# A change to a kernel

A Trainium2 kernel in Tile for eight cores. Each change is traced through the code before it is run; then its result is given, and at the end why.

## The inputs

From the reference program:

~~~python
D_MODEL = 1024
BATCH = 1
SEQ = 512
DEPTH = 1
GDN_HEADS = 8
GDN_HEAD_DIM = 64
GDN_WIDTH = GDN_HEADS * GDN_HEAD_DIM
GDN_CONV = 4
GDN_CHUNK = 64
RWKV_HEADS = 8
RWKV_HEAD_DIM = 64
RWKV_WIDTH = RWKV_HEADS * RWKV_HEAD_DIM
DECAY_LORA = 64
ICLR_LORA = 64
GATE_LORA = 160
RWKV_COLS = 3 * RWKV_WIDTH + DECAY_LORA + ICLR_LORA + GATE_LORA
IN_SIZES = (3 * GDN_WIDTH, GDN_WIDTH, GDN_HEADS, GDN_HEADS, RWKV_COLS, D_MODEL, D_MODEL)
D_IN = 3 * GDN_WIDTH + GDN_WIDTH + 2 * GDN_HEADS + RWKV_COLS + 2 * D_MODEL
D_FF = 2816
FFN_CONV = 3
NORM_EPS = 1e-6
LNX_EPS = 64e-5
kernel_name = "hybrid_gdn_rwkv7_convglu_adaln"
_first_inputs = setup_float32
_narrow_inputs = setup_float32
~~~

The reference program's inputs, by name, type and shape, before any split over the cores:

~~~text
x: bfloat16 [1, 512, 1024]
c: bfloat16 [1, 1024]
w_ada: bfloat16 [1, 1024, 6144]
b_ada: bfloat16 [1, 6144]
norm1_w: bfloat16 [1, 1024]
w_in: bfloat16 [1, 1024, 5936]
conv_gdn: bfloat16 [1, 4, 1536]
a_log: bfloat16 [1, 8]
dt_bias: bfloat16 [1, 8]
onorm_gdn: bfloat16 [1, 64]
w_branch_gdn: bfloat16 [1, 512, 1024]
mu_rwkv: bfloat16 [1, 1824]
w0: bfloat16 [1, 512]
w2: bfloat16 [1, 64, 512]
a0: bfloat16 [1, 512]
a2: bfloat16 [1, 64, 512]
g2: bfloat16 [1, 160, 512]
k_k: bfloat16 [1, 512]
k_a: bfloat16 [1, 512]
r_k: bfloat16 [1, 8, 64]
lnx_w: bfloat16 [1, 512]
lnx_b: bfloat16 [1, 512]
w_branch_rwkv: bfloat16 [1, 512, 1024]
w_out: bfloat16 [1, 1024, 1024]
norm2_w: bfloat16 [1, 1024]
w_ffn_in: bfloat16 [1, 1024, 5632]
conv_ffn: bfloat16 [1, 3, 2816]
w_ffn_out: bfloat16 [1, 2816, 1024]
norm_f_w: bfloat16 [1024]
~~~

## The kernel

This version passes the check below. Parts that the changes do not touch are left out, as marked.

~~~python
import math
import numpy as np
import ml_dtypes
import concourse.bass as bass
from concourse import mybir
BF = mybir.dt.bfloat16
F32 = mybir.dt.float32
U16 = mybir.dt.uint16
I32 = mybir.dt.int32
ACT = mybir.ActivationFunctionType
ALU = mybir.AluOpType
GROUPS = [list(range(8))]
CORES = ("core_a", "core_b", "hbm")
T = 512
D = 1024
NEG = -1.0e30
def input_shard_spec():
    return {
        "c": (None, CORES),
        "w_ada": (None, CORES, None),
        "k_k": (None, CORES),
        "k_a": (None, CORES),
        "r_k": (None, CORES, None),
        "lnx_w": (None, CORES),
        "lnx_b": (None, CORES),
        "conv_ffn": (None, None, CORES),
        "w_ffn_out": (None, CORES, None),
    }
def _constants():
    cols = {}
    parts = []
    at = [0]
    def add(name, m):
        a = np.zeros((128, m.shape[1]), np.float32)
        a[: m.shape[0]] = m
        cols[name] = (at[0], m.shape[1])
        at[0] += m.shape[1]
        parts.append(a)
# ... lines 39 to 45 left out
    U = (s[:, None] <= s[None, :]).astype(np.float32)
# ... lines 47 to 62 left out
BANK = dict(
# ... lines 64 to 70 left out
def kernel(tc, ins, outs):
    nc = tc.nc
    ctab_np, ccols = _constants()
    ctab = nc.inline_tensor(ctab_np, name="ctab")
    NCC = ctab_np.shape[1]
    with tc.manual_schedule():
        _body(tc, nc, ins, outs, ctab, ccols, NCC)
def _body(tc, nc, ins, outs, ctab, ccols, NCC):
    mult, add, sub, mx = ALU.mult, ALU.add, ALU.subtract, ALU.max
    V, A, P, PE = nc.vector, nc.scalar, nc.gpsimd, nc.tensor
    with tc.sbuf_pool(name="sb", bufs=1) as sb, tc.psum_pool(name="ps", bufs=1) as pp:
        def st(shape, dt, name, tag=None):
            return sb.tile(shape, dt, name=name, tag=tag or name)
        def ps(name, dt=F32, cols=512, bank=None):
            return pp.tile([128, cols], dt, name=name, tag="bank%d" % (BANK[name] if bank is None else bank))
        nrs = [0]
        def rsqrt(x, scale, eps, p, n):
            nrs[0] += 1
            xe = st([p, n], F32, "rs_x%d" % nrs[0])
            y = st([p, n], F32, "rs_y%d" % nrs[0])
            t = st([p, n], F32, "rs_t%d" % nrs[0])
            V.tensor_scalar(xe[:], x, scale, eps, mult, add)
            V.tensor_scalar(y[:].bitcast(I32), xe[:].bitcast(I32), -0.5, float(0x5F3759DF), mult, add)
            for _ in range(2):
                V.tensor_tensor(t[:], y[:], y[:], mult)
                V.scalar_tensor_tensor(t[:], t[:], -0.5, xe[:], mult, mult)
                V.scalar_tensor_tensor(y[:], t[:], 1.5, y[:], add, mult)
            return y
        def mm(out, lhsT, rhs, start=True, stop=True):
            PE.matmul(out, lhsT, rhs, start=start, stop=stop, skip_group_check=True)
        wz = st([128, 512], BF, "wz")
# ... lines 102 to 106 left out
        NCA = ccols["U"][0]
        NCB = ccols["mt1"][0]
# ... lines 109 to 114 left out
        def C(name, p0=0, p1=128):
            o, n = ccols[name]
            return cst[p0:p1, o : o + n]
# ... lines 118 to 127 left out
        w_in = ins["w_in"]
        def wload(dst, c0, n, dyn, eng=nc.sync):
            src = w_in[0, :, bass.ds(pid * dyn + c0, n)] if dyn else w_in[0, :, c0 : c0 + n]
            eng.dma_start(out=dst, in_=src.rearrange("(k p) c -> p k c", p=128))
        WL = st([128, 8, 384], BF, "WL")
# ... lines 133 to 140 left out
        Wall = st([128, 8, 4, 128], BF, "Wall")
# ... lines 142 to 149 left out
        g2a = st([128, 64], BF, "g2a")
        g2b = st([32, 64], BF, "g2b")
# ... lines 152 to 178 left out
        def block(name, top, bot, n=128):
            t = st([128, n], BF, name)
            V.memset(t[:], 0.0)
            V.memset(t[0:64, 0:64], top)
            if bot:
                V.memset(t[64:128, 64:128], bot)
            return t
# ... lines 186 to 194 left out
        RX = st([128, 8, 7, 64], BF, "RX")
        RXs = st([128, 8, 7, 64], BF, "RXs", "RXs")
        MS = st([128, 8, 4], F32, "MS")
        MSs = st([128, 8, 4], F32, "MSs")
        V.memset(RXs[64:128, :, 3, 0:1], 1.0)
        V.memset(MSs[:, :, 2], 1.0)
        V.memset(MSs[64:128, :, 0], 1.0)
        V.memset(MSs[64:128, :, 1], -1.0)
        P.memset(tts[0][64:128, :], 0.0)
        vr2 = st([4, 128], BF, "vr2")
        V.memset(vr2[:], 0.0)
        cfr = st([9, 128], BF, "cfr")
        V.memset(cfr[:], 0.0)
        mod_p = st([128, 48], F32, "mod_p")
        mod_g0 = st([128, 8, 16], F32, "mod_g0")
        mod_g1 = st([128, 8, 32], F32, "mod_g1")
        hT = [st([128, 2, 65], BF, "hT%d" % i) for i in range(4)]
        Hk = [st([128, 8, 2, 64], BF, "Hk%d" % i) for i in range(4)]
        LRr = st([128, 8, 2, 64], BF, "LRr")
        G = st([128, 8, 64], BF, "G")
        gts = [st([128, 8, 64], BF, "gts%d" % i) for i in range(2)]
        gtr = [st([128, 8, 64], BF, "gtr%d" % i) for i in range(2)]
        Os = st([128, 8, 64], BF, "Os")
        Or = st([128, 8, 64], BF, "Or")
        h2s = [st([128, 2, 64], BF, "h2s%d" % i) for i in range(4)]
        phf = st([128, 128], F32, "phf")
        fr = [st([128, 8, 64], BF, "fr%d" % j) for j in range(8)]
        ofs = st([128, 512], BF, "ofs")
        ofr = st([128, 8, 512], BF, "ofr")
        shared = [mod_g0, mod_g1, MS, LRr, Or, ofr] + gtr + Hk + fr
        with tc.collective(replica_groups=GROUPS, shared_outs=[t[:] for t in shared] + [RX[0:64, :, 1:3], RX[64:128, :, 2:7]], sems=30) as cc:
            nsem = [0]
            def send(dst, src, **kw):
                s = cc.sems[nsem[0]]
                nsem[0] += 1
                inc = cc.remote_dma_broadcast_einops(dst, src, remote_sem=s, **kw)
                cc.wait_inc(s, inc, acquire=[dst])
            def warm(n, cols=512, bank=5):
                pwz = ps("pwz", bank=bank)
                for _ in range(n):
                    mm(pwz[:, 0:cols], wz[:, 0:128], wz[:, 0:cols])
            def sl(c):
                return slice(64 * c, 64 * c + 64)
            h3 = lambda t: t.rearrange("p (h t) -> p h t", h=8)
            c3 = lambda t: t[:].rearrange("p (c d) -> p c d", c=8)
            HV = [(0, 64), (64, 128)]
            warm(8, bank=0)
            ss = st([65, 2], F32, "ss")
            junk = st([65, 2, 512], BF, "junk", "RH")
            A.activation(junk[:, 0, :], xl[:, 0:512], ACT.Square, accum_out=ss[:, 0:1])
            V.scalar_tensor_tensor(junk[:, 1, :], xl[:, 512:1024], 1.0, xl[:, 512:1024], mult, mult, accum_out=ss[:, 1:2])
            pm = ps("pm")
            for j in range(16):
                mm(pm[:, j : j + 1], wada0[:, 128 * j : 128 * j + 128], cond[:])
            warm(6, bank=2)
            A.activation(mod_p[:, 0:16], pm[:, 0:16], ACT.Copy, scale=0.5)
            send(mod_g0[:], mod_p[:, 0:16], repeat="R p f -> S p R f")
            nc.gpsimd.dma_start(out=wlr[0:64, :], in_=ins["w2"][0, :, :])
            nc.gpsimd.dma_start(out=wlr[64:128, :], in_=ins["a2"][0, :, :])
            nc.gpsimd.dma_start(out=wrow[:], in_=ins["w0"][:, :])
            P.memset(RX[0:64, :, 3:5, :], 1.0)
            P.memset(tts[1][64:128, :], 1.0)
            P.memset(tts[2][64:128, :], 1.0)
            A.copy(WL[0:1, 0, 0:1], mod_p[0:1, 0:1])
            nc.scalar.dma_start(out=adt[:, 0, :], in_=ins["a_log"][:, :].to_broadcast([64, 8]))
            nc.scalar.dma_start(out=adt[:, 1, :], in_=ins["dt_bias"][:, :].to_broadcast([64, 8]))
            A.preload_act_table_set("natural_log_exp_and_others")
            wload(WL[:, :, 0:288], 2064 + 1536, 288, 0)
            nc.sync.dma_start(
                out=vr[0:12, 0:64],
                in_=ins["conv_gdn"][0, :, :].rearrange("j (g c) -> g j c", g=3)[:, :, bass.ds(pid * 64, 64)],
            )
            nc.sync.dma_start(
                out=vr[0:12:4, 64:128],
                in_=mu[0, 0:1536].rearrange("(g c) -> g c", g=3)[:, bass.ds(pid * 64, 64)],
            )
            nc.sync.dma_start(out=pmask[:], in_=ctab[:, bass.ds(pid + ccols["first"][0], 1)])
            sst = st([65, 1], F32, "sst")
            V.tensor_tensor(sst[:], ss[:, 0:1], ss[:, 1:2], add)
# ... lines 274 to 277 left out
            PE.transpose(pdr[:, 0:67], drow[:], C("ident", 0, 67)[:, 0:67])
            dcol = st([128, 67], F32, "dcol")
            V.tensor_copy(dcol[:], pdr[:, 0:67])
            pt = [ps("pt%d" % i) for i in range(4)]
            for k in range(8):
# ... lines 283 to 286 left out
            warm(2, bank=0)
            def modsum(dst, g, n, bias):
                V.tensor_reduce(dst, g[:].rearrange("p r f -> p f r"), mybir.AxisListType.X, add)
                V.tensor_tensor(dst, dst, bias, add)
# ... lines 291 to 319 left out
            def lora(i0, i1):
                for k in range(8):
                    for i in range(i0, i1):
                        mm(plo[:, 65 * i : 65 * i + 65], WL[:, k, 128 * i : 128 * i + 128], hT[k // 2][:, k % 2, :], start=(k == 0 and i == 0), stop=(k == 7))
# ... lines 324 to 346 left out
            def mix(i0, i1):
                n = i1 - i0
                V.tensor_tensor(lt[:, i0:i1], plo3[:, i0:i1, 0:64], dcol[:, 64 + i0 : 64 + i1].unsqueeze(2).to_broadcast([128, n, 64]), mult)
                V.tensor_tensor(lu[:, i0:i1], plo3[:, i0:i1, 1:65], mixw[:, i0:i1].unsqueeze(2).to_broadcast([128, n, 64]), mult)
                V.tensor_scalar(lt[:, i0:i1, 0], lt[:, i0:i1, 0], pmk[:], None, mult)
                V.tensor_tensor(lu[:, i0:i1], lu[:, i0:i1], lt[:, i0:i1], add)
            mix(0, 1)
            def sigm(dst, src, bias):
                A.activation(dst, src, ACT.Exp, scale=-1.0)
                A.activation(dst, dst, ACT.Ln, scale=2.0**-64, bias=tiny[0 : dst.shape[0]])
                A.activation(dst, dst, ACT.Exp, scale=-1.0, bias=bias)
            LR = st([128, 1, 64], BF, "LR")
            lth = st([128, 2, 64], F32, "lth")
            LRG = st([128, 2, 64], BF, "LRG")
# ... lines 361 to 385 left out
            def proj(p, W, n, k0, k1):
                for k in range(k0, k1):
                    mm(p[0:n, :].rearrange("p (r t) -> p r t", r=8), W[:, k, 0:n], Hk[k // 2][:, :, k % 2, :], start=(k == 0), stop=(k == 7))
            def conv4(raw, g, q, j0=0, j1=4):
                for j in range(j0, j1):
                    mm(q[:], dg[:, 4 * g + j, :], raw[:, j : j + T], start=(j == 0), stop=(j == 3))
                return q
            p2 = ps("p2")
            proj(p2, W2, 128, 0, 2)
            proj(p2, W2, 128, 2, 4)
            warm(1, 128, bank=4)
            proj(p2, W2, 128, 4, 8)
            pza = ps("pza")
            mm(pza[0:64, :], ones64[0:1], wrow[:], start=True, stop=False)
            mm(h3(pza[64:128, :]), C("I64", 64, 128), vcb[64:128, 18:26].unsqueeze(2).to_broadcast([64, 8, 64]), start=True, stop=False)
            for h in range(8):
                mm(pza[64:128, sl(h)], wlr[64:128, sl(h)], LR[64:128, 0, :], start=False, stop=(h == 7))
            mm(pza[0:64, :], LR[0:64, 0, :], wlr[0:64, :], start=False)
            pcl = ps("pcl")
            mm(pcl[0:64, 0:8], C("SL", 0, 64), gb[:], start=True, stop=False)
            mm(pcl[0:64, 0:8], C("I64", 0, 64), lb[:], start=False)
            mm(pcl[0:64, 8:16], C("U", 0, 64), gb[:], start=False)
            zf = st([128, T], F32, "zf", "ri2")
            A.activation(zf[:], pza[:], ACT.Tanh, scale=0.5)
            for i in range(8, 12):
                P.tensor_scalar(dg[:, i, :], ident, taps[:, i : i + 1], None, mult)
            V.tensor_copy(raws[0][:, 3 : T + 3], p2[:])
            V.tensor_scalar(RXs[:, :, 6, :], h3(zf[:]), 1.0, lwc[:], add, mult)
            kc = conv4(raws[0], 1, ps("kc"))
            e1p = ps("e1p")
            mm(h3(e1p[0:64, :]), ones64[0:64], gU[:])
            for h in range(8):
                mm(e1p[64:128, sl(h)], RXs[0:64, h, 6, :], C("U", 0, 64))
            pmd = ps("pmd")
            mm(h3(pmd[0:64, :]), C("I64", 0, 64), C("mbig", 0, 64).unsqueeze(1).to_broadcast([64, 8, 64]), start=True, stop=False)
            mm(h3(pmd[0:64, :]), C("UN", 0, 64), gb[:].unsqueeze(2).to_broadcast([64, 8, 64]), start=False, stop=False)
            mm(h3(pmd[0:64, :]), C("I64", 0, 64), lb[:].unsqueeze(2).to_broadcast([64, 8, 64]), start=False, stop=False)
            mm(h3(pmd[0:64, :]), ones64[0:64], gU[:], start=False)
            A.activation(tts[0][0:64, :], kc[0:64, :], ACT.Tanh, scale=0.5)
            V.tensor_copy(cf[64:128, 0:1], vc[64:128, 16:17])
# ... lines 426 to 432 left out
            V.tensor_tensor(sq2[:], sk[:], sk[:], mult)
            A.activation(RXs[:, :, 2, :], h3(e1p[:]), ACT.Exp)
            A.activation(RXs[64:128, :, 5, :], h3(e1p[64:128, :]), ACT.Exp, scale=-1.0, bias=lnh[64:128])
            V.tensor_copy(RXs[64:128, :, 3, 1:64], RXs[64:128, :, 2, 0:63])
            V.tensor_tensor(RXs[64:128, :, 4, :], RXs[64:128, :, 6, :], RXs[64:128, :, 5, :], mult)
            send(RX[64:128, :, 2:7], RXs[64:128, :, 2:7], rearrange="R p S i f -> S p R i f")
            A.activation(RXs[0:64, :, 1, :], h3(pmd[0:64, :]), ACT.Exp)
            send(RX[0:64, :, 1:3], RXs[0:64, :, 1:3], rearrange="R p S i f -> S p R i f")
            A.preload_act_table_set("natural_log_exp_and_others")
            H = {}
            def pe_g(i):
                if i == 0:
                    H["pg"] = ps("pg")
                    mm(h3(H["pg"][64:128, :]), g2a[:], LRr[:, :, 0, :], start=True, stop=False)
                else:
                    mm(h3(H["pg"][64:128, :]), g2b[:], LRr[0:32, :, 1, :], start=False)
            WG = st([128, 8, 256], BF, "WG")
            P.tensor_copy(WG[0:1, 0, 0:1], RXs[0:1, 0, 1, 0:1])
            wload(WG[:, :, 0:128], 3888, 128, 128)
            wload(WG[:, :, 128:256], 4912, 128, 128)
            p1 = ps("p1")
            proj(p1, W1, 128, 0, 5)
            pn2 = ps("pn2")
            mm(pn2[:], bones[:], sq2[:])
            proj(p1, W1, 128, 5, 8)
            lora(1, 3)
            ri2 = st([128, T], F32, "ri2")
            A.activation(ri2[:], pn2[:], ACT.Ln, bias=cf[:, 1:2])
            A.activation(ri2[:], ri2[:], ACT.Exp, scale=-0.5)
            A.activation(MSs[0:64, :, 0:2].rearrange("p h i -> p i h"), pcl[0:64, 0:16].rearrange("p (i h) -> p i h", i=2), ACT.Exp)
            A.activation(MSs[:, :, 3], h3(e1p[:])[:, :, 63], ACT.Exp)
            pvr2 = ps("pvr2", BF, 1024)
            PE.transpose(pvr2[:, 0:4], vr2[:], C("ident", 0, 4)[:, 0:4])
            p3 = ps("p3")
            proj(p3, W3, 128, 0, 8)
            for i in range(4):
                V.tensor_scalar(dg[:, i, :], ident, taps[:, i : i + 1], None, mult)
            V.tensor_copy(RX[64:128, :, 0:2, :].rearrange("p c i t -> p c (i t)"), C("mdbot", 64, 128).unsqueeze(1).to_broadcast([64, 8, 128]))
            for i in (1, 2):
                A.activation(lt[:, i], plo3[:, i, 0:64], ACT.Copy, scale=dcol[:, 64 + i : 65 + i])
                A.activation(lu[:, i], plo3[:, i, 1:65], ACT.Copy, scale=mixw[:, i : i + 1])
            P.tensor_scalar(lt[:, 1:3, 0], lt[:, 1:3, 0], pmk[:], None, mult)
            P.tensor_tensor(lu[:, 1:3], lu[:, 1:3], lt[:, 1:3], add)
            A.activation(lth[:], lu[:, 1:3, :], ACT.Exp, scale=-1.0)
            A.copy(raws[2][:, 3 : T + 3], p3[:])
            A.activation(lth[:], lth[:], ACT.Ln, scale=2.0**-64, bias=tiny[:])
            A.activation(LRG[:], lth[:], ACT.Exp, scale=-1.0, bias=sb1[:])
            send(LRr[:], LRG[:], repeat="R p i f -> S p R i f")
            WB = st([128, 8, D], BF, "WB")
            A.copy(WB[0:1, 0, 0:1], sq2[0:1, 0:1])
            nc.sync.dma_start(out=WB[0:64], in_=ins["w_branch_gdn"][0, :, :].rearrange("(r p) c -> p r c", p=64))
            nc.sync.dma_start(out=WB[64:128], in_=ins["w_branch_rwkv"][0, :, :].rearrange("(r p) c -> p r c", p=64))
            WO = st([128, 8, D], BF, "WO")
            nc.sync.dma_start(out=WO[:], in_=ins["w_out"][0, :, :].rearrange("(k p) c -> p k c", p=128))
            KN = st([128, T], BF, "KN")
            ARQ = st([128, 3, T], BF, "ARQ")
            KB = st([128, T], BF, "KB")
            uk = st([128, T], BF, "uk")
            kp = st([128, T], BF, "kp")
            kt = st([128, T], BF, "kt")
# ... lines 493 to 495 left out
            V.tensor_scalar(MSs[0:64, :, 1], MSs[0:64, :, 1], -1.0, None, mult)
            send(MS[:], MSs[:], rearrange="R p S f -> S p R f")
            V.tensor_tensor(h3(ARQ[:, 0, :]), h3(KN[:]), RX[:, :, 3, :], mult)
            V.tensor_tensor(h3(KB[:]), h3(KN[:]), RX[:, :, 4, :], mult)
            V.tensor_copy(vc2[:], pvr2[:, 0:4])
            LA0 = [st([128, 4, 64], BF, "LA0%d" % g) for g in range(2)]
# ... lines 502 to 504 left out
            LB = [[st([128, 4, 64], BF, "LB%d_%d" % (i, g)) for g in range(2)] for i in range(5)]
            LEV = (2, 4, 8, 16, 32)
            I64 = C("I64")
            mb = lambda n: C(n).unsqueeze(1).to_broadcast([128, 4, 64])
            Ib4 = I64.unsqueeze(1).to_broadcast([128, 4, 64])
            dpc = st([128, 8, 64], BF, "dpc")
            Kd = st([128, 8, 64], BF, "Kd")
            RH = st([128, 8, 128], BF, "RH")
            VT = st([128, 8, 64], BF, "VT")
            KT = st([128, 8, 64], BF, "KT")
# ... lines 515 to 525 left out
            ge = [st([128, T], F32, "ge%d" % i, ["ge0", "ri2"][i]) for i in range(2)]
            def s_exp(dst, src):
                A.activation(dst, src, ACT.Exp, scale=-1.0)
            def s_ln(dst):
                A.activation(dst, dst, ACT.Ln, scale=2.0**-64, bias=tiny[0 : dst.shape[0]])
            def s_fin(dst, src, bias):
                A.activation(dst, src, ACT.Exp, scale=-1.0, bias=bias)
            def pe_z(k0, k1):
                if k0 == 0:
                    H["p6"] = ps("p6")
                proj(H["p6"], W6, 64, k0, k1)
            colb = lambda i: MS[:, :, i].unsqueeze(2).to_broadcast([128, 8, 64])
            XT = []
            pr0 = [ps("pr0a"), ps("pr0b")]
# ... lines 540 to 571 left out
            def pe_qnorm():
                H["pn1"] = ps("pn1")
                mm(H["pn1"][:], bq[0:64], sq1[0:64])
            def pe_att():
                H["pr1"] = ps("pr1")
                for c in range(8):
                    mm(H["pr1"][0:64, sl(c)], KB[0:64, sl(c)], ARQ[0:64, 1, sl(c)])
                    mm(H["pr1"][64:128, sl(c)], KB[64:128, sl(c)], ARQ[64:128, 2, sl(c)])
            def pe_ak(i):
                p = H["pk%d" % i] = ps("pk%d" % i)
                for c in range(8):
                    mm(p[64:128, sl(c)], kt[64:128, sl(c)], ARQ[64:128, 2 * i, sl(c)])
            def pe_ta():
                ta_ = H["ta"] = ps("ta_")
                for c in range(8):
                    mm(ta_[0:64, sl(c)], KB[0:64, sl(c)], I64[0:64])
                    mm(ta_[64:128, sl(c)], ARQ[64:128, 0, sl(c)], I64[64:128])
            def pe_tk():
                tk = H["tk"] = ps("tk")
                for c in range(8):
                    mm(tk[0:64, sl(c)], KB[0:64, sl(c)], I64[0:64])
                    mm(tk[64:128, sl(c)], KB[64:128, sl(c)], dpc[64:128, c, :])
            def pe_tv():
                tv = H["tv"] = ps("tv")
                for c in range(8):
                    mm(tv[0:64, sl(c)], S3[0:64, sl(c)], C("cmat", 0, 64))
                    mm(tv[64:128, sl(c)], S3[64:128, sl(c)], C("cmat", 64, 128))
            def pe_tkd():
                tkd = H["tkd"] = ps("tkd")
                for c in range(8):
                    mm(tkd[64:128, sl(c)], kt[64:128, sl(c)], dpc[64:128, c, :])
            def pe_pav():
                H["pav"] = ps("pav")
                for c in range(8):
                    mm(H["pav"][64:128, sl(c)], AK0[64:128, c, :], VT[64:128, c, :])
            def pe_gate(i, k0, k1):
                if k0 == 0:
                    H["pgt%d" % i] = ps("pgt%d" % i)
                p = H["pgt%d" % i]
                for k in range(k0, k1):
                    mm(p[:].rearrange("p (r t) -> p r t", r=8), WG[:, k, 128 * i : 128 * i + 128], Hk[k // 2][:, :, k % 2, :], start=(k == 0), stop=(k == 7))
            def pe_bonus():
                H["pb"] = ps("pb")
                mm(H["pb"][64:128, :], rkm[64:128, :], rk2[64:128, :])
            def pe_mod2(j0, j1):
                if j0 == 0:
                    H["pm2"] = ps("pm2")
                pm2 = H["pm2"]
                for j in range(j0, j1):
                    mm(pm2[:, j : j + 1], wada[:, 128 * j : 128 * j + 128], cond[:])
            def mod2_send():
                pm2 = H["pm2"]
                V.tensor_scalar(mod_p[:, 16:48], pm2[:, 0:32], 0.5, None, mult)
                send(mod_g1[:], mod_p[:, 16:48], repeat="R p f -> S p R f")
            def level(l, pe_fill=(), act_fill=(), pe_post=()):
# ... lines 627 to 632 left out
                    py = ps("py", bank=e0 + g)
# ... lines 634 to 649 left out
                for g in range(2):
                    X, Xt = XT[g]
                    X2 = None
                    if l < 4:
                        for i in range(4):
                            for p0, p1_ in HV:
                                mm(pz1[g][p0:p1_, sl(i)], Xt[p0:p1_, i, :], Yb[g][p0:p1_, i, :], start=False)
                        X2 = st([128, 4, 64], BF, "X%d_%d" % (g, l), "Xn%d_%d" % (g, l % 2))
                        A.copy(al(X2), pz1[g][:, 0:256])
# ... lines 659 to 667 left out
            P.tensor_tensor(
                dpc[64:128],
                C("I64", 64, 128).unsqueeze(1).to_broadcast([64, 8, 64]),
                MS[64:128, :, 3].unsqueeze(2).to_broadcast([64, 8, 64]),
                mult,
            )
            def l0():
                V.tensor_scalar(h3(uk[64:128, :]), RX[64:128, :, 6, :], cf[64:128, 5:6], cf[64:128, 6:7], mult, add)
                V.tensor_tensor(kp[64:128, :], S2[64:128, :], uk[64:128, :], mult)
                V.tensor_tensor(h3(kt[64:128, :]), h3(kp[64:128, :]), RX[64:128, :, 5, :], mult)
                q_s[2]()
            def l1():
                V.tensor_tensor(S1[:], tts[1][:], qc[:], mult)
                V.tensor_tensor(RH[:, :, 0:64], c3(H["ta"]), colb(1), mult)
                P.tensor_tensor(sq1[0:64, :], S1[0:64, :], S1[0:64, :], mult)
                s_exp(vt, vcv[0:64, :])
            def l2():
                s_ln(vt)
                P.tensor_copy(phf[:], C("ph"))
                P.tensor_scalar(rkm[:], ones64[:], vc2[:, 2:3], 0.25, mult, mult)
                P.tensor_scalar(cf[:, 7:8], vc2[:, 0:1], 0.5, None, mult)
                P.tensor_scalar(cf[:, 8:9], vc2[:, 1:2], 0.5, None, mult)
                P.tensor_tensor(rk2[64:128, :], S1[64:128, :], kp[64:128, :], mult)
            def l3():
                V.tensor_tensor(AK0[64:128], c3(H["pk0"])[64:128], RX[64:128, :, 0, :], mult)
                s_fin(vt, vt, sb0[0:64])
                V.tensor_tensor(S3[:], tts[2][:], vcv[:], mult)
                P.memset(G2[0:64, :], 0.0)
            def l4():
                V.tensor_copy(VT[:].rearrange("p c d -> p (c d)"), H["tv"][:])
                A.activation(ri1[:], H["pn1"][:], ACT.Ln, bias=cf[:, 2:3])
                P.tensor_copy(RH[0:64, :, 64:128], VT[0:64])
            pe_z(0, 2)
            level(0, [pe_ta], [l0], [lambda: pe_z(2, 3)])
            level(1, [], [l1], [lambda: pe_z(3, 4)])
            level(2, [lambda: pe_ak(0)], [l2], [lambda: pe_z(4, 5)])
            level(3, [pe_qnorm], [l3], [lambda: pe_z(5, 6)])
            level(4, [pe_tv, pe_tk, pe_tkd], [l4])
            pe_pav()
            A.activation(RH[64:128, :, 64:128], c3(H["pav"])[64:128], ACT.Copy, scale=-1.0)
            A.copy(KT[64:128].rearrange("p c d -> p (c d)"), H["tkd"][64:128, :])
            V.tensor_tensor(Kd[:], c3(H["tk"]), colb(0), mult)
            pe_bonus()
            V.tensor_tensor(bv[64:128, :], H["pb"][64:128, :], S3[64:128, :], mult)
            P.tensor_scalar(bv[64:128, :], bv[64:128, :], cf[64:128, 8:9], None, add)
            wada = st([128, 4096], BF, "wada", "Wall")
            nc.sync.dma_start(out=wada[:], in_=ins["w_ada"][0, :, 2048:6144])
            WF = st([128, 8, 704], BF, "WF")
            for h in range(2):
                nc.sync.dma_start(
                    out=WF[:, :, 352 * h : 352 * h + 352],
                    in_=ins["w_ffn_in"][0, :, bass.ds(pid * 352 + 2816 * h, 352)].rearrange("(k p) c -> p k c", p=128),
                )
            FT = [(0, 128), (128, 128), (256, 96)]
            WFO = st([128, 3, D], BF, "WFO", "RXs")
            for i, (o, n) in enumerate(FT):
                nc.sync.dma_start(out=WFO[0:n, i, :], in_=ins["w_ffn_out"][0, o : o + n, :])
            for i, (o, n) in enumerate(FT):
                nc.sync.dma_start(out=cfr[3 * i : 3 * i + 3, 0:n], in_=ins["conv_ffn"][0, :, o : o + n])
            wfb = st([128, 512], BF, "wfb")
            for h in range(2):
                nc.sync.dma_start(
                    out=wfb[64 * h : 64 * h + 64, :],
                    in_=ins["norm_f_w"][512 * h : 512 * h + 512].rearrange("(o f) -> o f", o=1).to_broadcast([64, 512]),
                )
            WU = [st([128, 4, 128], BF, "WU%d" % g) for g in range(2)]
            for g in range(2):
                pw_ = ps("pw", bank=[3, 4][g])
                for i in range(4):
                    c = 4 * g + i
                    for p0, p1 in HV:
                        mm(pw_[p0:p1, 128 * i : 128 * i + 128], XT[g][1][p0:p1, i, :], RH[p0:p1, c, :])
                dst = WU[g][:].rearrange("p c d -> p (c d)")
                if g == 0:
                    A.copy(dst, pw_[:])
                    A.activation(ri1[:], ri1[:], ACT.Exp, scale=-0.5)
                else:
                    V.tensor_copy(dst, pw_[:])
            pe_z(6, 8)
            s_exp(z1[:], H["p6"][0:64, :])
# ... lines 748 to 752 left out
            MT = [st([128, 4, 64], BF, "MT%d" % h) for h in range(2)]
            S = st([128, 8, 64], BF, "S")
            def pre(c):
                for p0, p1 in HV:
                    if c:
                        mm(pmt[c // 4][p0:p1, sl(c % 4)], wu(p0, p1, c, 0, 64), Kd[p0:p1, c, :])
                    mm(pch[p0:p1, sl(c)], Kd[p0:p1, c, :], wu(p0, p1, c, 64, 128), start=(c == 0), stop=False)
                    if p0:
                        mm(pch[p0:p1, sl(c)], KT[p0:p1, c, :], VT[p0:p1, c, :], start=False, stop=False)
            for c in range(4):
                pre(c)
# ... lines 764 to 770 left out
            def chain(c):
                for p0, p1 in HV:
                    mm(pch[p0:p1, sl(c)], MT[c // 4][p0:p1, c % 4, :], S[p0:p1, c, :], start=False)
                V.scalar_tensor_tensor(S[:, c + 1, :], S[:, c, :], MS[:, c, 3:4], pch[:, sl(c)], mult, add)
            def yintra(c):
                for p0, p1 in HV:
                    mm(py[c // 4][p0:p1, sl(c % 4)], wu(p0, p1, c, 64, 128), LA1[p0:p1, c, :], start=(c % 4 == 0), stop=False)
                    if p0:
                        mm(py[c // 4][p0:p1, sl(c % 4)], VT[p0:p1, c, :], AK1[p0:p1, c, :], start=False, stop=False)
            def ystate(c):
                for p0, p1 in HV:
                    mm(py[c // 4][p0:p1, sl(c % 4)], S[p0:p1, c, :], QT[p0:p1, sl(c)], start=False)
            sqy = [st([128, 256], BF, "sqy%d" % h) for h in range(2)]
            riy = [st([128, 256], F32, "riy%d" % h) for h in range(2)]
            t1 = [st([128, 256], F32, "t1%d" % h) for h in range(2)]
            def ynorm1():
                pms = [ps("pms0"), ps("pms1")]
                for h in range(2):
                    hs = slice(256 * h, 256 * h + 256)
                    A.activation(sqy[h][:], py[h][:, 0:256], ACT.Square)
                    V.scalar_tensor_tensor(t1[h][:], py[h][:, 0:256], cf[:, 7:8], Gf[:, hs], mult, mult)
                    mm(pms[h][:, 0:256], bo64[:], sqy[h][:])
                for h in range(2):
                    A.activation(riy[h][:], pms[h][:, 0:256], ACT.Ln, bias=cf[:, 3:4])
                for h in range(2):
                    A.activation(riy[h][:], riy[h][:], ACT.Exp, scale=-0.5)
            def ynorm2():
                for h in range(2):
                    V.tensor_tensor(t1[h][:], t1[h][:], riy[h][:], mult)
                for h in range(2):
                    hs = slice(256 * h, 256 * h + 256)
                    V.tensor_tensor(Os[:].rearrange("p c t -> p (c t)")[:, hs], t1[h][:], G2[:, hs], add)
            gpl = lambda t: t[:].rearrange("p (s t) -> p s t", s=8)
            ak1 = lambda h: V.tensor_tensor(AK1[64:128, 4 * h : 4 * h + 4], c3(H["pk1"])[64:128, 4 * h : 4 * h + 4], RX[64:128, 4 * h : 4 * h + 4, 1, :], mult)
            la1 = lambda h: V.tensor_tensor(LA1[:, 4 * h : 4 * h + 4], c3(H["pr1"])[:, 4 * h : 4 * h + 4], RX[:, 4 * h : 4 * h + 4, 1, :], mult)
            V.tensor_tensor(h3(ARQ[:, 2, :]), h3(ARQ[:, 1, :]), RX[:, :, 2, :], mult)
            chain(1)
            pe_g(0)
# ... lines 809 to 818 left out
            pq = ps("pq")
            mm(pq[:], ident, ARQ[:, 2, :], start=True, stop=False)
            A.copy(z6[:], H["p6"][0:64, :])
            A.copy(Gf[64:128, :], H["pg"][64:128, :])
            P.tensor_tensor(Gf[0:64, :], z1[:], z6[:], mult)
            P.tensor_tensor(G2[64:128, :], bv[64:128, :], Gf[64:128, :], mult)
            chain(4)
            ak1(0)
            for c in range(8):
                for p0, p1 in HV:
                    mm(pq[p0:p1, sl(c)], wu(p0, p1, c, 0, 64), LA1[p0:p1, c, :], start=False, stop=(c == 7))
            QT = st([128, T], BF, "QT")
            A.copy(QT[:], pq[:])
# ... lines 832 to 849 left out
            pe_mod2(0, 32)
            ynorm2()
            send(Or[:], Os[:], rearrange="R p S f -> S p R f")
            s_exp(ge[0][:], H["pgt0"][:])
            s_ln(ge[0][:])
            s_fin(gts[0][:], gpl(ge[0]), sb0[:])
            send(gtr[0][:], gts[0][:], rearrange="R p S f -> S p R f")
            s_exp(ge[1][:], H["pgt1"][:])
            s_ln(ge[1][:])
            s_fin(gts[1][:], gpl(ge[1]), sb0[:])
            mod2_send()
            send(gtr[1][:], gts[1][:], rearrange="R p S f -> S p R f")
            pcf = ps("pcf", BF, 1024)
            PE.transpose(pcf[:, 0:9], cfr[:], C("ident", 0, 9)[:, 0:9])
            cfc = st([128, 9], F32, "cfc")
            V.tensor_copy(cfc[:], pcf[:, 0:9])
            mod2 = st([128, 32], F32, "mod2")
            modsum(mod2[:], mod_g1, 32, dcol[:, 24:56])
            A2 = st([128, 8], F32, "A2")
            V.scalar_tensor_tensor(A2[:], mod2[:, 16:24], 1.0, dcol[:, 56:64], add, mult)
            g2c = st([128, 8], F32, "g2c")
            V.tensor_scalar(g2c[:], mod2[:, 24:32], 0.5, None, mult)
            q4 = lambda t: t[:, 0:256].rearrange("p (k t) -> p k t", k=4)
            mT = [st([128, 4, 64], BF, "mT%d" % h) for h in range(2)]
            m1 = [st([128, 4, 64], F32, "mm1%d" % h, "t1%d" % h) for h in range(2)]
            m2 = [st([128, 4, 64], F32, "mm2%d" % h, "riy%d" % h) for h in range(2)]
            for h in range(2):
                hk = slice(4 * h, 4 * h + 4)
                pya, pyb = ps("pya%d" % h), ps("pyb%d" % h)
                for jj in range(4):
                    j = 4 * h + jj
                    for r in range(8):
                        mm(pya[:, sl(jj)], WB[0:64, r, 128 * j : 128 * j + 128], Or[0:64, r, :], start=(jj == 0 and r == 0), stop=(r == 7))
                        mm(pyb[:, sl(jj)], WB[64:128, r, 128 * j : 128 * j + 128], Or[64:128, r, :], start=(jj == 0 and r == 0), stop=(r == 7))
                V.tensor_tensor(m1[h][:], gtr[0][:, hk, :], q4(pya), mult)
                V.tensor_tensor(m2[h][:], gtr[1][:, hk, :], q4(pyb), mult)
                V.tensor_tensor(mT[h][:], m1[h][:], m2[h][:], add)
            x2 = [st([128, 4, 64], F32, "x2%d" % h, ["z1", "ri1"][h]) for h in range(2)]
            z2 = [st([128, 4, 64], F32, "z2%d" % h, ["tt0", "vt"][h]) for h in range(2)]
            sqx = [st([128, 4, 64], BF, "sqx%d" % h, "sqy%d" % h) for h in range(2)]
            pn = ps("pn")
            po = [ps("po0"), ps("po1")]
            for kh in range(2):
                for j in range(8):
                    for kk in range(4):
                        k = 4 * kh + kk
                        mm(po[j // 4][:, sl(j % 4)], WO[:, k, 128 * j : 128 * j + 128], mT[kh][:, kk, :], start=(j % 4 == 0 and k == 0), stop=(k == 7))
                if kh == 0:
                    warm(2)
            for h in range(2):
                hk = slice(4 * h, 4 * h + 4)
                V.tensor_tensor(x2[h][:], q4(po[h]), mod2[:, hk].unsqueeze(2).to_broadcast([128, 4, 64]), mult)
                V.tensor_tensor(x2[h][:], x2[h][:], xlT[h][:], add)
                A.activation(sqx[h][:], x2[h][:], ACT.Square)
            for h in range(2):
                hk = slice(4 * h, 4 * h + 4)
                V.tensor_tensor(z2[h][:], x2[h][:], A2[:, hk].unsqueeze(2).to_broadcast([128, 4, 64]), mult)
            for k in range(8):
                mm(pn[:, 0:64], o1024[:], sqx[k // 4][:, k % 4, :], start=(k == 0), stop=(k == 7))
            warm(8)
            rix = st([128, 64], F32, "rix")
            A.activation(rix[:], pn[:, 0:64], ACT.Ln, bias=epsc[:])
            A.activation(rix[:], rix[:], ACT.Exp, scale=-0.5)
            A.preload_act_table_set("exp_and_others")
            for i in range(4):
                k2 = slice(2 * (i % 2), 2 * (i % 2) + 2)
                zz2 = z2[i // 2]
                V.tensor_tensor(zz2[:, k2], zz2[:, k2], rix[:].unsqueeze(1).to_broadcast([128, 2, 64]), mult)
                V.tensor_tensor(h2s[i][:], zz2[:, k2], mod2[:, 8 + 2 * i : 10 + 2 * i].unsqueeze(2).to_broadcast([128, 2, 64]), add)
                send(Hk[i][:], h2s[i][:], repeat="R p k f -> S p R k f")
            xhi = st([128, 8, 64], BF, "xhi", "lw")
            xlo = st([128, 8, 64], BF, "xlo", "rk2")
            for h in range(2):
                hk = slice(4 * h, 4 * h + 4)
                P.tensor_copy(xhi[:, hk], x2[h][:])
                P.tensor_tensor(xlo[:, hk], x2[h][:], xhi[:, hk], sub)
            def ffmm(p, c0, n, k):
                mm(p[0:n, :].rearrange("p (r t) -> p r t", r=8), WF[:, k, c0 : c0 + n], Hk[k // 2][:, :, k % 2, :], start=(k == 0), stop=(k == 7))
            pgs = [ps("pg%d" % i) for i in range(3)]
            pus = [ps("pu%d" % i) for i in range(3)]
            for k in range(8):
                for i in range(2):
                    ffmm(pgs[i], FT[i][0], FT[i][1], k)
            for k in range(8):
                ffmm(pgs[2], FT[2][0], FT[2][1], k)
            for i, (o, n) in enumerate(FT):
                for k in range(8):
                    ffmm(pus[i], 352 + o, n, k)
            gxs = [st([128, T], F32, "gx%d" % i, ["tt1", "ge0", "bv"][i]) for i in range(3)]
            tgs = [st([128, T], BF, "tg%d" % i, ["sq1", "sq2", "uk"][i]) for i in range(3)]
            sgs = [st([128, T], BF, "sg%d" % i, ["S2", "S1", "S3"][i]) for i in range(3)]
            us = [st([128, T], BF, "u%d" % i, ["KB", "kp", "kt"][i]) for i in range(3)]
            def f_gx(i):
                o, n = FT[i]
                A.activation(gxs[i][0:n, :], pgs[i][0:n, :], ACT.Copy, scale=cfc[0:n, 3 * i + 2 : 3 * i + 3])
                for d in (1, 2):
                    V.scalar_tensor_tensor(
                        gxs[i][0:n, d:T], pgs[i][0:n, 0 : T - d], cfc[0:n, 3 * i + 2 - d : 3 * i + 3 - d], gxs[i][0:n, d:T], mult, add
                    )
            def f_tg(i):
                n = FT[i][1]
                A.activation(tgs[i][0:n, :], gxs[i][0:n, :], ACT.Tanh, scale=0.5)
            def f_sg(i):
                n = FT[i][1]
                V.scalar_tensor_tensor(sgs[i][0:n, :], tgs[i][0:n, :], 1.0, gxs[i][0:n, :], add, mult)
            def f_u(i):
                n = FT[i][1]
                V.tensor_tensor(us[i][0:n, :], sgs[i][0:n, :], pus[i][0:n, :], mult)
            f_gx(0)
# ... lines 959 to 969 left out
            f_u(2)
            fosb = st([128, 8, 8, 64], BF, "fosb", "Wall")
            fos = [fosb[:, j] for j in range(8)]
            order = [0, 4, 1, 5, 2, 6, 3, 7]
            pfs = {}
            def f_out(j, i0, i1):
                if i0 == 0:
                    pfs[j] = ps("pf%d" % j)
                for i in range(i0, i1):
                    n = FT[i][1]
                    mm(pfs[j][:], WFO[0:n, i, 128 * j : 128 * j + 128], us[i][0:n, :], start=(i == 0), stop=(i == 2))
            def f_send(n_, j):
                dst = fos[j].rearrange("p s t -> p (s t)")
                if n_ % 2 == 0:
                    A.activation(dst, pfs[j][:], ACT.Copy, scale=g2c[:, j : j + 1])
                else:
                    V.tensor_scalar(dst, pfs[j][:], g2c[:, j : j + 1], None, mult)
                send(fr[j][:], fos[j], rearrange="R p S f -> S p R f")
            for j in order[0:4]:
                f_out(j, 0, 2)
            for n_, j in enumerate(order[0:4]):
                f_out(j, 2, 3)
                f_send(n_, j)
            for n_, j in enumerate(order[4:8]):
                f_out(j, 0, 3)
                f_send(n_, j)
            pout = ps("pout")
            for j in order:
                h, q = j // 4, j % 4
                o = pout[64 * h : 64 * h + 64, 128 * q : 128 * q + 128]
                mm(o, xhi[:, j, :], ident, start=True, stop=False)
                mm(o, xlo[:, j, :], ident, start=False, stop=False)
                for r in range(8):
                    mm(o, fr[j][:, r, :], ident, start=False, stop=(r == 7))
            sqf = st([128, 512], BF, "sqf", "tt0")
            ssf = st([128, 1], F32, "ssf")
            A.activation(sqf[:], pout[:], ACT.Square, accum_out=ssf[:])
            pw2 = st([128, 512], F32, "pw2", "tt1")
            V.tensor_tensor(pw2[:], pout[:], wfb[:], mult)
            pfn = ps("pfn")
            mm(pfn[:, 0:1], phf[:], ssf[:])
            rf = st([128, 1], F32, "rf")
            A.activation(rf[:], pfn[:, 0:1], ACT.Ln, bias=epsc[:])
            A.activation(rf[:], rf[:], ACT.Exp, scale=-0.5)
            A.activation(ofs[:, 0:256], pw2[:, 0:256], ACT.Copy, scale=rf[:])
            V.tensor_scalar(ofs[:, 256:512], pw2[:, 256:512], rf[:], None, mult)
            for q in range(4):
                send(ofr[32 * q : 32 * q + 32], ofs[32 * q : 32 * q + 32], repeat="R p f -> S p R f")
        out = outs[0]
        for q in range(4):
            h, tt = q // 2, 32 * (q % 2)
            eng = nc.sync if q % 2 == 0 else nc.scalar
            eng.dma_start(
                out=out[0, :, 512 * h : 512 * h + 512].rearrange("(r t) f -> t r f", r=8)[tt : tt + 32],
                in_=ofr[32 * q : 32 * q + 32],
            )
~~~

## The check

Each version is built for the chip and then run in the instruction-level simulator with its race detector on. The run must end, and the outputs must be finite and agree with the reference within bounds. A version can fail by a data race, a semaphore race, a deadlock, NaN or inf, wrong values, a read of memory that it has not written, or a refusal by the build. The simulator fills memory that was never written with NaN and refuses most reads of bytes that still belong to an earlier tile. Tile gives a tile its slot at its first write; tiles of one tag take their slots in the order in which the code first writes them, while other ready work may be reordered; a deadlock over slots is found when the kernel is built.

## Change 1, to the kernel above

~~~diff
--- before.py
+++ after.py
@@ -210,7 +210,7 @@
         mod_g1 = st([128, 8, 32], F32, "mod_g1")
         hT = [st([128, 2, 65], BF, "hT%d" % i) for i in range(4)]
         Hk = [st([128, 8, 2, 64], BF, "Hk%d" % i) for i in range(4)]
-        LRr = st([128, 8, 2, 64], BF, "LRr")
+        LRr = [st([128, 8, 64], BF, "LRr%d" % i) for i in range(2)]
         G = st([128, 8, 64], BF, "G")
         gts = [st([128, 8, 64], BF, "gts%d" % i) for i in range(2)]
         gtr = [st([128, 8, 64], BF, "gtr%d" % i) for i in range(2)]
@@ -221,7 +221,7 @@
         fr = [st([128, 8, 64], BF, "fr%d" % j) for j in range(8)]
         ofs = st([128, 512], BF, "ofs")
         ofr = st([128, 8, 512], BF, "ofr")
-        shared = [mod_g0, mod_g1, MS, LRr, Or, ofr] + gtr + Hk + fr
+        shared = [mod_g0, mod_g1, MS, Or, ofr] + LRr + gtr + Hk + fr
         with tc.collective(replica_groups=GROUPS, shared_outs=[t[:] for t in shared] + [RX[0:64, :, 1:3], RX[64:128, :, 2:7]], sems=30) as cc:
             nsem = [0]
             def send(dst, src, **kw):
@@ -443,9 +443,9 @@
             def pe_g(i):
                 if i == 0:
                     H["pg"] = ps("pg")
-                    mm(h3(H["pg"][64:128, :]), g2a[:], LRr[:, :, 0, :], start=True, stop=False)
+                    mm(h3(H["pg"][64:128, :]), g2a[:], LRr[0][:], start=True, stop=False)
                 else:
-                    mm(h3(H["pg"][64:128, :]), g2b[:], LRr[0:32, :, 1, :], start=False)
+                    mm(h3(H["pg"][64:128, :]), g2b[:], LRr[1][0:32], start=False)
             WG = st([128, 8, 256], BF, "WG")
             P.tensor_copy(WG[0:1, 0, 0:1], RXs[0:1, 0, 1, 0:1])
             wload(WG[:, :, 0:128], 3888, 128, 128)
@@ -477,7 +477,8 @@
             A.copy(raws[2][:, 3 : T + 3], p3[:])
             A.activation(lth[:], lth[:], ACT.Ln, scale=2.0**-64, bias=tiny[:])
             A.activation(LRG[:], lth[:], ACT.Exp, scale=-1.0, bias=sb1[:])
-            send(LRr[:], LRG[:], repeat="R p i f -> S p R i f")
+            for i in range(2):
+                send(LRr[i][:], LRG[:, i], repeat="R p f -> S p R f")
             WB = st([128, 8, D], BF, "WB")
             A.copy(WB[0:1, 0, 0:1], sq2[0:1, 0:1])
             nc.sync.dma_start(out=WB[0:64], in_=ins["w_branch_gdn"][0, :, :].rearrange("(r p) c -> p r c", p=64))
@@ -710,8 +711,6 @@
             pe_bonus()
             V.tensor_tensor(bv[64:128, :], H["pb"][64:128, :], S3[64:128, :], mult)
             P.tensor_scalar(bv[64:128, :], bv[64:128, :], cf[64:128, 8:9], None, add)
-            wada = st([128, 4096], BF, "wada", "Wall")
-            nc.sync.dma_start(out=wada[:], in_=ins["w_ada"][0, :, 2048:6144])
             WF = st([128, 8, 704], BF, "WF")
             for h in range(2):
                 nc.sync.dma_start(
@@ -719,9 +718,8 @@
                     in_=ins["w_ffn_in"][0, :, bass.ds(pid * 352 + 2816 * h, 352)].rearrange("(k p) c -> p k c", p=128),
                 )
             FT = [(0, 128), (128, 128), (256, 96)]
-            WFO = st([128, 3, D], BF, "WFO", "RXs")
-            for i, (o, n) in enumerate(FT):
-                nc.sync.dma_start(out=WFO[0:n, i, :], in_=ins["w_ffn_out"][0, o : o + n, :])
+            wada = st([128, 4096], BF, "wada", "Wall")
+            nc.sync.dma_start(out=wada[:], in_=ins["w_ada"][0, :, 2048:6144])
             for i, (o, n) in enumerate(FT):
                 nc.sync.dma_start(out=cfr[3 * i : 3 * i + 3, 0:n], in_=ins["conv_ffn"][0, :, o : o + n])
             wfb = st([128, 512], BF, "wfb")
@@ -859,16 +857,14 @@
             s_fin(gts[1][:], gpl(ge[1]), sb0[:])
             mod2_send()
             send(gtr[1][:], gts[1][:], rearrange="R p S f -> S p R f")
+            WFO = st([128, 3, D], BF, "WFO", "RXs")
+            P.tensor_copy(WFO[0:1, 0, 0:1], gts[1][0:1, 0, 0:1])
+            for i, (o, n) in enumerate(FT):
+                nc.sync.dma_start(out=WFO[0:n, i, :], in_=ins["w_ffn_out"][0, o : o + n, :])
             pcf = ps("pcf", BF, 1024)
             PE.transpose(pcf[:, 0:9], cfr[:], C("ident", 0, 9)[:, 0:9])
             cfc = st([128, 9], F32, "cfc")
             V.tensor_copy(cfc[:], pcf[:, 0:9])
-            mod2 = st([128, 32], F32, "mod2")
-            modsum(mod2[:], mod_g1, 32, dcol[:, 24:56])
-            A2 = st([128, 8], F32, "A2")
-            V.scalar_tensor_tensor(A2[:], mod2[:, 16:24], 1.0, dcol[:, 56:64], add, mult)
-            g2c = st([128, 8], F32, "g2c")
-            V.tensor_scalar(g2c[:], mod2[:, 24:32], 0.5, None, mult)
             q4 = lambda t: t[:, 0:256].rearrange("p (k t) -> p k t", k=4)
             mT = [st([128, 4, 64], BF, "mT%d" % h) for h in range(2)]
             m1 = [st([128, 4, 64], F32, "mm1%d" % h, "t1%d" % h) for h in range(2)]
@@ -884,6 +880,12 @@
                 V.tensor_tensor(m1[h][:], gtr[0][:, hk, :], q4(pya), mult)
                 V.tensor_tensor(m2[h][:], gtr[1][:, hk, :], q4(pyb), mult)
                 V.tensor_tensor(mT[h][:], m1[h][:], m2[h][:], add)
+            mod2 = st([128, 32], F32, "mod2")
+            modsum(mod2[:], mod_g1, 32, dcol[:, 24:56])
+            A2 = st([128, 8], F32, "A2")
+            V.scalar_tensor_tensor(A2[:], mod2[:, 16:24], 1.0, dcol[:, 56:64], add, mult)
+            g2c = st([128, 8], F32, "g2c")
+            V.tensor_scalar(g2c[:], mod2[:, 24:32], 0.5, None, mult)
             x2 = [st([128, 4, 64], F32, "x2%d" % h, ["z1", "ri1"][h]) for h in range(2)]
             z2 = [st([128, 4, 64], F32, "z2%d" % h, ["tt0", "vt"][h]) for h in range(2)]
             sqx = [st([128, 4, 64], BF, "sqx%d" % h, "sqy%d" % h) for h in range(2)]
@@ -894,12 +896,9 @@
                     for kk in range(4):
                         k = 4 * kh + kk
                         mm(po[j // 4][:, sl(j % 4)], WO[:, k, 128 * j : 128 * j + 128], mT[kh][:, kk, :], start=(j % 4 == 0 and k == 0), stop=(k == 7))
-                if kh == 0:
-                    warm(2)
             for h in range(2):
-                hk = slice(4 * h, 4 * h + 4)
-                V.tensor_tensor(x2[h][:], q4(po[h]), mod2[:, hk].unsqueeze(2).to_broadcast([128, 4, 64]), mult)
-                V.tensor_tensor(x2[h][:], x2[h][:], xlT[h][:], add)
+                for k in range(4):
+                    V.scalar_tensor_tensor(x2[h][:, k], po[h][:, sl(k)], mod2[:, 4 * h + k : 4 * h + k + 1], xlT[h][:, k], mult, add)
                 A.activation(sqx[h][:], x2[h][:], ACT.Square)
             for h in range(2):
                 hk = slice(4 * h, 4 * h + 4)
@@ -916,7 +915,11 @@
                 zz2 = z2[i // 2]
                 V.tensor_tensor(zz2[:, k2], zz2[:, k2], rix[:].unsqueeze(1).to_broadcast([128, 2, 64]), mult)
                 V.tensor_tensor(h2s[i][:], zz2[:, k2], mod2[:, 8 + 2 * i : 10 + 2 * i].unsqueeze(2).to_broadcast([128, 2, 64]), add)
-                send(Hk[i][:], h2s[i][:], repeat="R p k f -> S p R k f")
+                if i == 0:
+                    for k in range(2):
+                        send(LRr[k][:], h2s[0][:, k], repeat="R p f -> S p R f")
+                else:
+                    send(Hk[i][:], h2s[i][:], repeat="R p k f -> S p R k f")
             xhi = st([128, 8, 64], BF, "xhi", "lw")
             xlo = st([128, 8, 64], BF, "xlo", "rk2")
             for h in range(2):
@@ -924,7 +927,7 @@
                 P.tensor_copy(xhi[:, hk], x2[h][:])
                 P.tensor_tensor(xlo[:, hk], x2[h][:], xhi[:, hk], sub)
             def ffmm(p, c0, n, k):
-                mm(p[0:n, :].rearrange("p (r t) -> p r t", r=8), WF[:, k, c0 : c0 + n], Hk[k // 2][:, :, k % 2, :], start=(k == 0), stop=(k == 7))
+                mm(p[0:n, :].rearrange("p (r t) -> p r t", r=8), WF[:, k, c0 : c0 + n], LRr[k][:] if k < 2 else Hk[k // 2][:, :, k % 2, :], start=(k == 0), stop=(k == 7))
             pgs = [ps("pg%d" % i) for i in range(3)]
             pus = [ps("pu%d" % i) for i in range(3)]
             for k in range(8):
@@ -980,7 +983,10 @@
                     mm(pfs[j][:], WFO[0:n, i, 128 * j : 128 * j + 128], us[i][0:n, :], start=(i == 0), stop=(i == 2))
             def f_send(n_, j):
                 dst = fos[j].rearrange("p s t -> p (s t)")
-                if n_ % 2 == 0:
+                if n_ == 7:
+                    A.activation(dst[:, 0:256], pfs[j][:, 0:256], ACT.Copy, scale=g2c[:, j : j + 1])
+                    V.tensor_scalar(dst[:, 256:512], pfs[j][:, 256:512], g2c[:, j : j + 1], None, mult)
+                elif n_ % 2 == 0:
                     A.activation(dst, pfs[j][:], ACT.Copy, scale=g2c[:, j : j + 1])
                 else:
                     V.tensor_scalar(dst, pfs[j][:], g2c[:, j : j + 1], None, mult)
@@ -992,7 +998,7 @@
                 f_send(n_, j)
             for n_, j in enumerate(order[4:8]):
                 f_out(j, 0, 3)
-                f_send(n_, j)
+                f_send(n_ + 4, j)
             pout = ps("pout")
             for j in order:
                 h, q = j // 4, j % 4
@@ -1002,12 +1008,14 @@
                 for r in range(8):
                     mm(o, fr[j][:, r, :], ident, start=False, stop=(r == 7))
             sqf = st([128, 512], BF, "sqf", "tt0")
-            ssf = st([128, 1], F32, "ssf")
-            A.activation(sqf[:], pout[:], ACT.Square, accum_out=ssf[:])
+            ssf = st([128, 2], F32, "ssf")
+            A.activation(sqf[:, 0:256], pout[:, 0:256], ACT.Square, accum_out=ssf[:, 0:1])
+            V.scalar_tensor_tensor(sqf[:, 256:512], pout[:, 256:512], 1.0, pout[:, 256:512], mult, mult, accum_out=ssf[:, 1:2])
             pw2 = st([128, 512], F32, "pw2", "tt1")
             V.tensor_tensor(pw2[:], pout[:], wfb[:], mult)
             pfn = ps("pfn")
-            mm(pfn[:, 0:1], phf[:], ssf[:])
+            mm(pfn[:, 0:1], phf[:], ssf[:, 0:1], start=True, stop=False)
+            mm(pfn[:, 0:1], phf[:], ssf[:, 1:2], start=False)
             rf = st([128, 1], F32, "rf")
             A.activation(rf[:], pfn[:, 0:1], ACT.Ln, bias=epsc[:])
             A.activation(rf[:], rf[:], ACT.Exp, scale=-0.5)
~~~

### Trace

Step 1, the diff in order.
- `LRr` becomes two tiles [128, 8, 64] BF, `LRr0` and `LRr1`, each 1024 B per partition. The old tile held 2048 B, so the space is equal.
- `shared` lists both tiles. The collective line keeps `sems=30`.
- `pe_g` reads `LRr[0][:]` and `LRr[1][0:32]`.
- One LRr send becomes two, `LRG[:, i]` to `LRr[i]`.
- The `wada` load (tag "Wall") moves after the WF loads. The WFO loads (tag "RXs") move after the gtr[1] send, behind a one-element `P.tensor_copy`.
- mod2, A2 and g2c are computed after the mT loop.
- `warm(2)` is dropped. x2 becomes four `scalar_tensor_tensor` per half.
- The second use of Hk[0] becomes two sends into LRr[0] and LRr[1], and `ffmm` reads those for k < 2.
- `f_send` splits the evacuation at n_ == 7, and the second loop passes n_ + 4.
- ssf becomes [128, 2], the square sum is split over ScalarE and VectorE, and two matmuls sum it in pfn.

Step 2, LRr layout. `LRG` is [128, 2, 64], so `LRG[:, i]` is [128, 64], and `repeat="R p f -> S p R f"` fills [128, 8, 64]. This is the form already used for mod_g0. `LRr[0][:]` has 8·64 = 512 columns against the 512 of `h3(H["pg"][64:128, :])`. `LRr[1][0:32]` is [32, 8, 64], matching the 32 rows of g2b. Shapes agree.

Step 3, LRr reuse. Can a peer's h2s write land in LRr[0] while this core still has `pe_g(0)` to read it? The peer makes h2s[0] from x2, then po, mT, and `Or` or `gtr` received from all cores. This core sends `Os` after `ynorm2`, which reads G2. `P.tensor_tensor(G2[64:128, :], bv[64:128, :], Gf[64:128, :], mult)` needs `A.copy(Gf[64:128, :], H["pg"][64:128, :])`, which reads the bank both pe_g matmuls write. `send(Or[:], Os[:], ...)` therefore closes it for both tiles: no peer can hold all of Or before this core has read LRr.
In `ffmm`, k = 0 reads LRr[0], k = 1 reads LRr[1], k = 2 reads Hk[1] at index 0, and k = 7 reads Hk[3] at index 1. h2s[0][:, k] holds chunks 0 and 1, so the mapping is right.

Step 4, semaphores. Each `send` runs `s = cc.sems[nsem[0]]` and `nsem[0] += 1`, with no wrap and no reuse. Counting the kernel before the change: mod_g0 1; the first fill of the four Hk tiles, in left-out lines; RX 2; LRr 1; MS 1; Or 1; gtr[0] 1; mod_g1 1; gtr[1] 1; Hk second fill 4; fr 8; ofr 4. The printed ones come to 1 + 2 + 1 + 1 + 1 + 1 + 1 + 1 + 4 + 8 + 4 = 25.
The first fill must exist: `proj(p2, W2, 128, 0, 2)` reads Hk, which is in `shared` as four separate tiles, and one send names one destination tile. Four sends there give 29, within 30, so the passing code has one spare. The send lines of the first fill are not shown; four is inferred from the four tiles and the four `hT` tiles.

Step 5, the count after the change. The LRr split adds one, giving 30. At i == 0 the inner loop `for k in range(2)` makes two sends where there was one, giving 31.
Indices, with four Hk sends first: mod_g0 0, Hk 1 to 4, RX 5 and 6, LRr 7 and 8, MS 9, Or 10, gtr[0] 11, mod_g1 12, gtr[1] 13. Then LRr reused 14 and 15, Hk[1..3] 16 to 18, fr 19 to 26, ofr 27 to 30. The ofr send with q = 3 asks for `cc.sems[30]`. `sems=30` provides indices 0 to 29, and no hunk raises it. The last send has no semaphore, so tracing the kernel ends there.

Step 6, the final square sum. `V.scalar_tensor_tensor(sqf[:, 256:512], pout[:, 256:512], 1.0, pout[:, 256:512], mult, mult, accum_out=...)` takes both tensor inputs from `pout`, a PSUM tile. The Trainium skill's PSUM page allows a VectorE instruction at most one tensor input from PSUM; given two, the second reads as zeros with no error. The earlier form of this idiom, on `xl`, is a VectorE square that does not name a ps tile. Here ssf[:, 1] would be 0 on the chip, dropping half of the sum and making rf too large. It is a second fault, an operand the hardware rules do not allow. A builder that checks operands meets it during tracing, ahead of the ofr sends; one that does not leaves it for the values.

Step 7, x2. `V.scalar_tensor_tensor(x2[h][:, k], po[h][:, sl(k)], mod2[...], xlT[h][:, k], mult, add)` has one PSUM input, a [128, 1] F32 scalar and xlT, which the old line already read in SBUF as [128, 4, 64] by chunk. At h = 1, k = 3 the column is mod2[:, 7:8], inside the old `hk` slice 4:8. It is legal and equal in value to the old pair.

Step 8, moved blocks. mod2's readers (x2, A2 in z2, h2s, g2c in f_send) all follow its new place. WFO's stub element is written by P, then by the DMA, and Tile orders overlapping writes to one tile. Its slot comes from RXs, whose last printed readers (the RX sends and the WG stub) are much earlier. wada still precedes `pe_mod2`, and fosb takes "Wall" only later. Dropping `warm(2)` removes only writes to the scratch `pwz`.

Step 9, f_send. Indices 4 to 7 keep the parity of 0 to 3. At 7, two disjoint 256-column halves of fos are written by A and V, and the send reads both. They share one PSUM bank, where Tile's bank tracking serializes the two engines. In pfn, start=True then start=False sums two products, as intended.

Step 10, weighing. Two faults stand, both certain on every schedule. The send count of 31 against 30 semaphores stops the build at the last ofr send, and the two-PSUM-input VectorE instruction is an illegal operand traced just before it. Either one ends in a refusal while the kernel is built, before any value is compared. The only doubt is the unseen first Hk fill, where three sends or fewer would be needed to fit 30; then the PSUM operand would decide, as a refusal or as wrong values. The forecast is a refusal by the build.

Verdict before the run: the build refuses it (chance of passing: 4 in 100).

### Result

The version was refused by the build.

~~~text
AssertionError: scalar_tensor_tensor: in0 and in1 cannot both be in PSUM; an instruction reads at most one non-scalar input from PSUM (copy one to SBUF first)
~~~

## Trying a fix

Step 6 found it: `in0` and `in1` of the new `scalar_tensor_tensor` are both `pout[:, 256:512]`. An SBUF copy supplies both inputs. Step 5's separate shortage, 31 sends against `sems=30`, is mended too; 32 keeps its inferred spare.

~~~diff
--- before.py
+++ after.py
@@ -223,5 +223,5 @@
         ofr = st([128, 8, 512], BF, "ofr")
         shared = [mod_g0, mod_g1, MS, Or, ofr] + LRr + gtr + Hk + fr
-        with tc.collective(replica_groups=GROUPS, shared_outs=[t[:] for t in shared] + [RX[0:64, :, 1:3], RX[64:128, :, 2:7]], sems=30) as cc:
+        with tc.collective(replica_groups=GROUPS, shared_outs=[t[:] for t in shared] + [RX[0:64, :, 1:3], RX[64:128, :, 2:7]], sems=32) as cc:
             nsem = [0]
             def send(dst, src, **kw):
@@ -1011,5 +1011,7 @@
             ssf = st([128, 2], F32, "ssf")
             A.activation(sqf[:, 0:256], pout[:, 0:256], ACT.Square, accum_out=ssf[:, 0:1])
-            V.scalar_tensor_tensor(sqf[:, 256:512], pout[:, 256:512], 1.0, pout[:, 256:512], mult, mult, accum_out=ssf[:, 1:2])
+            pcp = st([128, 256], F32, "pcp", "ge0")
+            V.tensor_copy(pcp[:], pout[:, 256:512])
+            V.scalar_tensor_tensor(sqf[:, 256:512], pcp[:], 1.0, pcp[:], mult, mult, accum_out=ssf[:, 1:2])
             pw2 = st([128, 512], F32, "pw2", "tt1")
             V.tensor_tensor(pw2[:], pout[:], wfb[:], mult)
~~~

The square now reads only SBUF, and its copy has one PSUM input. The copy takes 1024 B of tag `ge0`, whose 2048 B tile `gx1` was last read before `us[1]` was made, so no space is added. The 31 inferred sends fit 32 semaphores. The remaining risks are a left-out send or a limit on semaphores, and the LRr reuse, which `Or` orders. Passing is likely. Chance of passing: 80 in 100.

The patched version passed the check.

The run confirms that both hunks together pass; the patched version was not run on a chip. It cures the operand fault and keeps the split square, giving up only the direct read: VectorE first copies half of `pout`. `sems=32` was not tested alone, so whether 30 or 31 would do is unproven; 31 sends and the spare rest on a guess at left-out lines. Another place to mend is the square itself, with a single-input ScalarE activation.

## Why change 1 failed

A VectorE instruction may take at most one tensor input from PSUM. The message states the rule at build time, and the Trainium skill's PSUM page gives it for the chip, where the second input would read as zeros. Before the change, ScalarE alone squared `pout` with a single input, so the rule was never touched; the earlier square of this form reads `xl`, for which no `ps(...)` call is printed.

No run showed a second fault: the assertion fires before the `ofr` sends are traced.

On a chip. The build refuses this version, so no program exists and nothing reaches a chip.

The trace in hindsight. The forecast was right, and step 6 decided it. Step 10 names the PSUM operand as "traced just before" the last send, which the result bears out. The printed sends recount to 25 before the change and 27 after; the four first Hk sends, giving 29 and 31, are inferred from left-out lines. The patched version's `sems=32` fits that count but does not prove it. Step 10's "Either one ends in a refusal" is thus shown only for the operand, and whether index 30 would have failed stays open. Its "both certain on every schedule" overstates the semaphore count, as the step's own closing doubt admits.

To carry over. When work on a PSUM tile moves from a ScalarE activation to a VectorE two-input instruction, check the memory of both tensor inputs: squaring a PSUM tile by naming it twice breaks the one-PSUM-input rule. When sends are split, count them against the `sems` of the collective as well.
